# A change to a kernel

A Trainium2 kernel in Tile. Each change is traced through the code before it is run; then its result is given, and at the end why.

## The inputs

From the reference program:

~~~python
D_MODEL = 1024
BATCH = 1
SEQ = 256
DEPTH = 1
HEAD_DIM = 64
MOBA_HEADS = 8
MOBA_BLOCK = 256
MOBA_TOPK = 3
MOBA_Q_CHUNK = 8
DSA_HEADS = 8
DSA_TOPK = 256
DSA_Q_CHUNK = 16
IDX_HEADS = 8
IDX_DIM = 64
MEM_LEN = 256
X_HEADS = 4
X_HEAD_DIM = 128
ROPE_THETA = 10000.0
RMS_EPS = 1e-6
N_BRANCH = 3
MOBA_W = MOBA_HEADS * HEAD_DIM
DSA_W = DSA_HEADS * HEAD_DIM
X_W = X_HEADS * X_HEAD_DIM
IN_SIZES = (MOBA_W, MOBA_W, MOBA_W, MOBA_W, DSA_W, DSA_W, DSA_W, DSA_W,
            IDX_HEADS * IDX_DIM, IDX_DIM, IDX_HEADS, X_W, X_W, N_BRANCH * D_MODEL)
IN_WIDTH = 4 * MOBA_W + 4 * DSA_W + IDX_HEADS * IDX_DIM + IDX_DIM + IDX_HEADS + 2 * X_W + N_BRANCH * D_MODEL
kernel_name = 'hybrid_moba_dsa_xattn_gated_block'
NEG_INF = -jnp.inf
_drawn_inputs = setup_inputs
def setup_inputs(seed: int = 0) -> dict:
    key = jax.random.key(seed)
    ks = jax.random.split(key, 12)
    f32 = jnp.float32
    nrm = lambda k, shape, s: jax.random.normal(k, shape, f32) * s
    return {
        'x': nrm(ks[0], (BATCH, SEQ, D_MODEL), 1.0),
        'mem': nrm(ks[1], (BATCH, MEM_LEN, D_MODEL), 1.0),
        'g_in': 1.0 + nrm(ks[2], (DEPTH, D_MODEL), 0.02),
        'w_in': nrm(ks[3], (DEPTH, D_MODEL, IN_WIDTH), D_MODEL ** -0.5),
        'b_merge': nrm(ks[4], (DEPTH, N_BRANCH * D_MODEL), 0.1),
        'g_mem': 1.0 + nrm(ks[5], (DEPTH, D_MODEL), 0.02),
        'w_mem_kv': nrm(ks[6], (DEPTH, D_MODEL, 2 * X_W), D_MODEL ** -0.5),
        'w_up_moba': nrm(ks[7], (DEPTH, MOBA_W, D_MODEL), MOBA_W ** -0.5),
        'w_up_dsa': nrm(ks[8], (DEPTH, DSA_W, D_MODEL), DSA_W ** -0.5),
        'w_up_cross': nrm(ks[9], (DEPTH, X_W, D_MODEL), X_W ** -0.5),
        'w_out': nrm(ks[10], (DEPTH, D_MODEL, D_MODEL), D_MODEL ** -0.5),
        'g_final': 1.0 + nrm(ks[11], (D_MODEL,), 0.02),
    }
def setup_inputs(seed=0):
    import zlib
    import numpy as np
    out = dict(_drawn_inputs(seed))
    spreads = {}
    factors = {'g_in': 5.924, 'b_merge': 8.0, 'g_mem': 8.0, 'g_final': 2.828}
    for name, (base, spread) in spreads.items():
        noise = np.random.default_rng([zlib.crc32(name.encode()), seed]).standard_normal(out[name].shape)
        drawn = base * np.exp(spread * noise) if base else spread * noise
        out[name] = __import__('jax').numpy.asarray(drawn.astype(out[name].dtype))
    for name, factor in factors.items():
        out[name] = (out[name] * factor).astype(out[name].dtype)
    return out
~~~

## The kernel

This version passes the check below. Parts that the changes do not touch are left out, as marked.

~~~python
from collections import defaultdict
from contextlib import ExitStack, nullcontext
import concourse.bass as bass
import concourse.tile as tile
from concourse import mybir
from concourse._compat import with_exitstack
F32 = mybir.dt.float32
F32R = mybir.dt.float32r
AF = mybir.ActivationFunctionType
OP = mybir.AluOpType
AX = mybir.AxisListType
P = 128
S = 256
D = 1024
NK = D // P
NH = 8
HD = 64
XH = 4
TOPK = 64
EPS = 1e-6
NEG = -1e30
TAKEN = -3e38
IN_BLOCKS = [
# ... lines 24 to 43 left out
IN_BLOCKS = [
    (name + suffix, part)
    for name, parts in IN_BLOCKS
    for suffix, part in (
        (("", [(parts[0][0], P)]), ("+", [(parts[0][0] + P, P)]))
        if sum(c for _, c in parts) == 2 * P else (("", parts),)
    )
]
SPLIT_AHEAD = 3
LOAD_AHEAD = 6
WRAW = 4
WARM = 9
HALVED = 2
ORDER = (
    "mk0", "mk1", "i0", "dq0", "xq0", "i1", "dq1", "dk0", "dk1", "xk0", "xq1", "dv", "xk1",
    "xv", "mg0", "mg1", "dg0", "dg1", "xg0", "xg1", "l10", "l01", "l00", "u00", "l02", "u10",
    "l20", "l03", "u01", "u02", "l21", "u03", "u20", "l11", "u11", "l22", "l23", "u21", "l12",
    "l13", "u12", "u13", "u23", "u22",
)
LOAD_ROWS = -2
X_STATS = 6
IDX = (27, 29, 33.5)
TURNS = (('mq', 8.5, 15.5), ('mk', 13.5, 20.5), ('dq', 27, 30), ('dk', 34, 37.5))
M_PAIRS = ((23, 25.5), (24, 27.5), (26.5, 29.5), (29.5, 31.5))
D_PAIRS = ((43.5, 47.5), (47.5, 49), (52, 53.5), (54.5, 55.5))
X_HEADS = ((41.5, 44), (44.5, 46.5), (49, 51), (50.5, 52.5))
GATES = 59.5
LO_BEHIND = {29: "mpl0"}
MEM = (2, 7, 11, 15, 21.5)
def block_places(blocks, nk):
    places, at = {}, 0
    for name, parts in blocks:
        n = sum(c for _, c in parts)
        places[name] = (at, n)
        at += P * nk * n
    return places
class Steps:
    def __init__(self):
        self.steps = []
        self.side = defaultdict(list)
        self.first = {}
        self.end = {}
    def add(self, load, mm):
        self.steps.append((load, mm))
    def at(self, step, fn, *args):
        self.side[step].append((fn, args))
@with_exitstack
def hybrid_layer_kernel(
# ... lines 92 to 104 left out
):
    nc = tc.nc
    const = ctx.enter_context(tc.tile_pool(name="const", bufs=1))
    raws = ctx.enter_context(tc.tile_pool(name="raws", bufs=4))
    ws = ctx.enter_context(tc.tile_pool(name="ws", bufs=SPLIT_AHEAD + 2))
    work = ctx.enter_context(tc.tile_pool(name="work", bufs=2))
    keep = ctx.enter_context(tc.tile_pool(name="keep", bufs=1))
    psum = ctx.enter_context(tc.tile_pool(name="psum", bufs=1, space=bass.MemoryType.PSUM))
# ... lines 113 to 115 left out
    at = plan.at
    def k4(nm, dt=F32):
        return keep.tile([P, 4, S], dt, name=nm, tag="t4", bufs=6)
    cst = const.tile([P, 512], F32, name="cst")
    x_first = const.tile([P, S + 2 * NK + 24], F32, name="x_first")
    ones = const.tile([P, P], F32, name="ones")
    eps_t = const.tile([P, 1], F32, name="eps_t")
    tab = const.tile([P, 2, P], F32, name="tab")
    tabT = const.tile([P, 2, S], F32, name="tabT")
    bias_c = const.tile([P, 3 * P], F32, name="bias_c")
    iw = const.tile([P, 2, NH], F32, name="iw")
    rB = const.tile([P, S], F32, name="rB")
    mB = const.tile([P, S], F32, name="mB")
    xs_rstd = const.tile([P, 2], F32, name="xs_rstd")
    ident_r = const.tile([P, P], F32R, name="ident_r")
    x_rstd = const.tile([P, 2], F32, name="x_rstd")
    m_rstd = const.tile([P, 2], F32, name="m_rstd")
# ... lines 133 to 136 left out
    def load_act(src_t, gcol, nm, pair, queue=nc.sync):
        if pair == 0:
            acts[nm, "raw"] = raws.tile([P, NK, S], F32, name=f"{nm}T", tag="xr", bufs=1)
            acts[nm] = [
                keep.tile([P, NK, S], F32R, name=f"{nm}{p}", tag=f"{nm}{p}") for p in ("hi", "lo")
# ... lines 142 to 152 left out
    def split_act(raw, hi, lo, gcol, pair, nm):
        for j in range(2):
            k = 2 * pair + j
            g = x_first[:, S + gcol + k : S + gcol + k + 1]
            src = x_first[:, 0:S] if nm == "x" and k == 0 else raw[:, j, :]
            nc.scalar.activation(hi[:, k, :], src, AF.Copy, scale=g)
            nc.vector.scalar_tensor_tensor(
                lo[:, k, :], src, g, hi[:, k, :].bitcast(F32),
                op0=OP.mult, op1=OP.subtract,
            )
        if nm == "e":
            square_sum(raw, nm, pair)
    def square_sum(raw, nm, pair):
        sq = work.tile([P, 2, S], F32, name=f"{nm}sq{pair}", tag=("nat" if pair == 0 else "gate"),
                       bufs=3)
        nc.scalar.activation(sq, raw, AF.Square)
        if pair == 0:
            acts[nm, "sq"] = sq
        else:
            nc.vector.tensor_tensor(acts[nm, "sq"], acts[nm, "sq"], sq, op=OP.add)
    def row_sums(nm):
        ps = psum.tile([P, 512], F32, name=f"{nm}ss", tag="tp", bufs=1)
        for t in range(2):
            for j in range(2):
                nc.tensor.matmul(
                    ps[:, t : t + 1], acts[nm, "sq"][:, j, t * P : (t + 1) * P], ones[:, 0:1],
                    start=j == 0, stop=j == 1,
                )
        return ps[:, 0:2]
    def rsqrt(r, ss, nm):
        v, sd, e = (work.tile([P, 2], F32, name=f"{nm}n{i}", tag=f"n{i}") for i in range(3))
        nc.vector.tensor_scalar(v, ss, 1.0 / D, EPS, op0=OP.mult, op1=OP.add)
        nc.scalar.activation(sd, v, AF.Sqrt)
        nc.vector.reciprocal(r, sd)
        nc.vector.tensor_tensor(e, r, r, op=OP.mult)
        nc.vector.tensor_tensor(e, e, v, op=OP.mult)
        nc.vector.tensor_scalar(e, e, -0.5, 1.5, op0=OP.mult, op1=OP.add)
        nc.vector.tensor_tensor(r, r, e, op=OP.mult)
    loaded, halves = {}, {}
    last_hi = [None]
    def load_weights(s, j=None, queue=nc.sync):
        src, off, nk_all, n, k0, nk = plan.steps[s][0]
        if not j:
            loaded[s] = raws.tile([P, nk, n], F32, name=f"w{s}r", tag="wraw", bufs=WRAW)
        a, b = (0, nk) if j is None else (j, j + 1)
        v = bass.AP(
            tensor=src.tensor, offset=src.offset + off + (k0 + a) * n,
            ap=[[nk_all * n, P], [1, (b - a) * n]],
        )
        queue.dma_start(loaded[s][:, a:b, :].rearrange("p k n -> p (k n)"), v)
    marks = {}
    def split_weights(s):
        raw = loaded.pop(s)
        shape = list(raw.shape)
        hi = ws.tile(shape, F32R, name=f"w{s}h", tag="whi")
        lo = ws.tile(shape, F32R, name=f"w{s}l", tag="wlo")
        part = 1 if s < HALVED + 2 else shape[1]
        for j in range(0, shape[1], part):
            ks = slice(j, j + part)
            last_hi[0] = nc.scalar.copy(hi[:, ks, :], raw[:, ks, :]).ins
            with tc.issue_after(marks[LO_BEHIND[s]]) if s in LO_BEHIND else nullcontext():
                nc.vector.tensor_sub(lo[:, ks, :], raw[:, ks, :], hi[:, ks, :].bitcast(F32))
        halves[s] = (hi, lo)
    def product(ps, a, b, first, last):
        (ah, al), (bh, bl) = a, b
        nc.tensor.matmul(ps, ah, bh, start=first, stop=False)
        nc.tensor.matmul(ps, ah, bl, start=False, stop=False)
        nc.tensor.matmul(ps, al, bh, start=False, stop=last)
    accs = {}
    def acc_bank(nm):
        tag, bufs = {"mq1": ("sc", 2), "mk0": ("y", 1)}.get(nm[0:3], ("mm", 4))
        return psum.tile([P, 512], F32, name=f"{nm}ps", tag=tag, bufs=bufs)
    def acc_tiles(nm):
        accs[nm] = [acc_bank(f"{nm}_{t}") for t in range(2)]
    def gemm(nm, act, src, place, nk=NK):
        off, n = place
        plan.first[nm] = len(plan.steps)
        for k0 in range(0, nk, 2):
            def mm(w, half, k0=k0):
                if k0 + half == 0:
                    acc_tiles(nm)
                a = act()
                k = k0 + half
                for i, (p, q) in enumerate(((0, 0), (0, 1), (1, 0))):
                    for t in range(2):
                        nc.tensor.matmul(
                            accs[nm][t][:, :n], a[p](k, slice(t * P, (t + 1) * P)),
                            w[q][:, half, :], start=k + i == 0, stop=k + i == nk + 1,
                        )
            plan.add((src, off, nk, n, k0, 2), mm)
        plan.end[nm] = len(plan.steps)
    def products_t(ps, w, act, ks, nk, cols):
        a = act()
        for kk, k in enumerate(ks):
            product(
                ps, (w[0][:, kk, cols], w[1][:, kk, cols]),
                (a[0](k, slice(0, S)), a[1](k, slice(0, S))), k == 0, k == nk - 1,
            )
    def gemm_t(nm, act, src, off):
        plan.first[nm] = len(plan.steps)
        for f in range(2):
            def mm(w, half, f=f):
                if f + half == 0:
                    accs[nm] = acc_bank(nm).rearrange("p (f s) -> p f s", f=2)
                products_t(
                    accs[nm][:, f, :], [p[:, 4 * half : 4 * half + 4, :] for p in w],
                    act, range(4 * half, 4 * half + 4), NK, slice(0, P),
                )
            plan.add((src, off + f * P * NK * P, NK, P, 0, NK), mm)
        plan.end[nm] = len(plan.steps)
    def gemm_u(nm, act, src, off):
        plan.first[nm] = len(plan.steps)
        def mm(w, half):
            if half == 0:
                accs[nm] = acc_bank(nm).rearrange("p (f s) -> p f s", f=2)
            products_t(accs[nm][:, half, :], w, act, range(4), 4, slice(half * P, half * P + P))
        plan.add((src, off, 4, 2 * P, 0, 4), mm)
        plan.end[nm] = len(plan.steps)
    def gemm_kv(nm, off):
        for k0 in range(0, NK, 4):
            def mm(w, half, k0=k0):
                if k0 + half == 0:
                    accs[nm] = [acc_bank(f"{nm}_{f}")[:, 0:S] for f in range(2)]
                for f in range(2):
                    products_t(
                        accs[nm][f], [p[:, 2 * half : 2 * half + 2, :] for p in w], act_m,
                        range(k0 + 2 * half, k0 + 2 * half + 2), NK, slice(f * P, f * P + P),
                    )
            plan.add((w_kv, off, NK, 2 * P, k0, 4), mm)
        plan.end[nm] = len(plan.steps)
    def gemm_k(nm, act, src, place):
        off, n = place
        for k0 in range(0, NK, 2):
            def mm(w, half, k0=k0):
                if k0 + half == 0:
                    for hf in range(2):
                        accs[f"{nm}{hf}"] = [acc_bank(f"{nm}{hf}_{f}")[:, 0:S] for f in range(2)]
                for f in range(4):
                    products_t(
                        accs[f"{nm}{f // 2}"][f % 2], [p[:, half : half + 1, :] for p in w],
                        act, (k0 + half,), NK, slice(f * P, f * P + P),
                    )
            plan.add((src, off, NK, n, k0, 2), mm)
    def blocks_of(pair):
        return [lambda k, c, p=p: p[:, k, c] for p in pair]
    def act_x():
        return blocks_of(acts["x"])
    def act_m():
        return blocks_of(acts["e"])
    gated_y, u_split = {}, {}
    gemm("mv", act_x, w_in, in_places["mv"])
    gemm_k("mq", act_x, w_in, in_places["mq"])
    plan.steps = [plan.steps[4 * b + r] for r in range(4) for b in range(2)]
    plan.end.update({"mv": 7, "mq": 8, "mq0": 8, "mq1": 8})
    for nm in ORDER:
        if nm in ("i0", "i1", "dv"):
            gemm(nm, act_x, w_in, in_places[nm])
        elif nm == "xv":
            gemm(nm, act_m, w_kv, (P * NK * 512, 512))
        elif nm[0:2] == "xk":
            gemm_kv(nm, P * NK * 256 * int(nm[2]))
        elif nm[0] == "u":
            b, c = int(nm[1]), int(nm[2])
# ... lines 316 to 319 left out
    def rope(z, nh, t, r, nm):
        w = nh * HD
        t1 = work.tile([P, 512], F32, name=f"{nm}t1", tag="t1")
        t2 = work.tile([P, 512], F32, name=f"{nm}t2", tag="t2")
# ... lines 324 to 336 left out
    def nat_tile(nm):
        return work.tile([P, 512], F32, name=nm, tag="nat", bufs=3)
    idx = {}
    def idx_evac0():
        for t in range(2):
            idx["nat", t] = nat_tile(f"iq{t}")
            z = accs["i0"][t]
            rope(z[:, 0:256], 4, t, idx["nat", t][:, 0:256], f"i0{t}")
            nc.vector.tensor_scalar(
                iw[:, t, :], z[:, 256:264], x_rstd[:, t : t + 1], float(NH**-0.5),
                op0=OP.mult, op1=OP.mult,
            )
    def idx_evac1():
        for t in range(2):
            z = accs["i1"][t]
            rope(z[:, 0:256], 4, t, idx["nat", t][:, 256:512], f"i1{t}")
            ik = work.tile([P, HD], F32, name=f"ik{t}", tag="ik")
            rope(z[:, 256:320], 1, t, ik, f"ik{t}")
            qs = idx["qs", t] = k4(f"iqs{t}", F32R).rearrange("p a b -> p (a b)").rearrange(
                "p (h d) -> p h d", h=NH
            )
            ks = work.tile([P, 2, P], F32R, name=f"iks{t}", tag="iks")
            q3 = idx["nat", t].rearrange("p (h d) -> p h d", h=NH)
            nc.scalar.copy(qs[:, :, 0:HD], q3)
            nc.vector.tensor_sub(qs[:, :, HD:P], q3, qs[:, :, 0:HD].bitcast(F32))
            nc.scalar.copy(ks[:, 0, 0:HD], ik)
            nc.vector.tensor_sub(ks[:, 0, HD:P], ik, ks[:, 0, 0:HD].bitcast(F32))
            nc.gpsimd.tensor_copy(ks[:, 1, 0:HD], ks[:, 0, HD:P])
            nc.gpsimd.tensor_copy(ks[:, 1, HD:P], ks[:, 0, 0:HD])
            idx["ks", t] = ks
    def idx_transpose(t):
        if t == 0:
            idx["q"] = [k4(f"iqT{j}", F32R) for j in range(2)]
            idx["k"] = keep.tile([P, 2, S], F32R, name="ikT", tag="ikT")
            for nm in ("sel", "acc", "wk"):
                idx[nm] = keep.tile([P, 3 * P], F32, name=nm, tag=nm)
        tok = slice(t * P, (t + 1) * P)
        for j in range(2):
            tp = psum.tile([P, 4, P], F32R, name=f"iqt{t}{j}", tag="sc", bufs=2)
            for g in range(4):
                nc.tensor.transpose(tp[:, g, :], idx["qs", t][:, 4 * j + g, :], ident_r)
            nc.scalar.copy(idx["q"][j][:, :, tok], tp)
        tp = psum.tile([P, 2, S], F32R, name=f"ikt{t}", tag="tp", bufs=1)
        for j in range(2):
            nc.tensor.transpose(tp[:, j, 0:P], idx["ks", t][:, j, :], ident_r)
        nc.vector.tensor_copy(idx["k"][:, :, tok], tp[:, :, 0:P])
    PARTS = ((0, slice(0, P)), (1, slice(P, 3 * P)))
    def scores(tiles, nm, b):
        q, k = ([big[nm + x, p] for p in range(2)] for x in "qk")
        for q0, c, n in ((0, 0, P), (P, P, S)):
            for i, (qp, kp) in enumerate(((0, 0), (0, 1), (1, 0))):
                for e in range(2):
                    own = slice(HD * e, HD * e + HD)
                    nc.tensor.matmul(
                        tiles[e][:, c : c + n], q[qp][own, b, q0 : q0 + P], k[kp][own, b, 0:n],
                        start=i == 0, stop=i == 2,
                    )
    def idx_head(g):
        lg = psum.tile([P, 512], F32, name=f"lg{g}", tag="sc", bufs=2)
        q = idx["q"][g // 4][:, g % 4, :]
        for q0, q1, c, n in ((0, P, 0, P), (P, S, P, S)):
            for j in range(2):
                nc.tensor.matmul(
                    lg[:, c : c + n], q[:, q0:q1], idx["k"][:, j, 0:n], start=j == 0, stop=j == 1
                )
        rl = work.tile([P, 3 * P], F32, name=f"rl{g}", tag="ms")
        nc.scalar.activation(rl, lg[:, : 3 * P], AF.Relu, scale=HD**-0.5)
        acc = idx["acc"]
        for t, c in PARTS:
            nc.vector.scalar_tensor_tensor(
                acc[:, c], rl[:, c], iw[:, t, g : g + 1], (bias_c if g == 0 else acc)[:, c],
                op0=OP.mult, op1=OP.add,
            )
    def idx_round(r):
        src, wk = idx["acc" if r == 0 else "wk"], idx["wk"]
        m8 = [work.tile([P, 8], F32, name=f"m8_{r}{t}", tag="m8", bufs=4) for t in range(2)]
        for t, c in PARTS:
            nc.vector.max(m8[t], src[:, c])
        for t, c in PARTS:
            nc.vector.match_replace(
                out=wk[:, c], in_to_replace=m8[t], in_values=src[:, c], imm_value=TAKEN
            )
    def idx_select():
        sel = idx["sel"]
        nc.vector.tensor_scalar(sel, idx["wk"], TAKEN / 2, NEG, op0=OP.is_gt, op1=OP.mult)
        nc.vector.tensor_add(sel, sel, bias_c)
    big = {}
    def qk_evac(nm, hf):
        if hf == 0:
            big[nm] = k4(f"{nm}T")
        dst, z = big[nm][:, 2 * hf : 2 * hf + 2, :], accs[f"{nm}{hf}"]
        if nm == "mq":
            for f in range(2):
                nc.scalar.copy(dst[:, f, :], z[f])
        else:
            nc.scalar.copy(dst, z)
    def qk_swap(nm):
        sw = work.tile([P, 4, S], F32, name=f"{nm}sw", tag="sw", bufs=1)
        for p in range(0, P, 32):
            nc.sync.dma_start(sw[p : p + 32], big[nm][p ^ 32 : (p ^ 32) + 32])
        big[nm, "sw"] = sw
    def qk_rope(nm):
        q, sw = big[nm], big.pop((nm, "sw"))
        cos, sin = (tabT[:, j, :].unsqueeze(1).to_broadcast([P, 4, S]) for j in range(2))
        nc.vector.tensor_tensor(q, q, cos, op=OP.mult)
        nc.vector.tensor_tensor(sw, sw, sin, op=OP.mult)
        nc.vector.tensor_tensor(q, q, sw, op=OP.add)
    def qk_halves(nm):
        hi, lo = (
            keep.tile([P, 4, S], F32R, name=f"{nm}{p}", tag=f"{nm[1]}{p}") for p in ("hi", "lo")
        )
        nc.scalar.copy(hi, big[nm])
        nc.vector.tensor_sub(lo, big[nm], hi.bitcast(F32))
        big[nm, 0], big[nm, 1] = hi, lo
    def pair_rows(r):
        return r.unsqueeze(1).to_broadcast([P, 2, S])
    def xk_evac(hf):
        if hf == 0:
            big["xk"] = (k4("xkh", F32R), k4("xkl", F32R))
        kh, kl = (p[:, 2 * hf : 2 * hf + 2, :] for p in big["xk"])
        sk = work.tile([P, 2, S], F32, name=f"xk{hf}", tag="nat", bufs=3)
        for f in range(2):
            nc.vector.tensor_tensor(sk[:, f, :], accs[f"xk{hf}"][f], mB, op=OP.mult)
        nc.scalar.copy(kh, sk)
        nc.vector.tensor_sub(kl, sk, kh.bitcast(F32))
    def xq_evac(hf):
        if hf == 0:
            big["xq"] = raws.tile([P, 2, 4, S], F32R, name="xqT", tag="xr", bufs=1)
        z = accs[f"xq{hf}"]
        qh, ql = (big["xq"][:, p, 2 * hf : 2 * hf + 2, :] for p in range(2))
        nc.scalar.copy(qh, z)
        nc.vector.tensor_sub(ql, z, qh.bitcast(F32))
    def xv_evac():
        big["xv"] = [
            k4(nm, F32R).rearrange("p a b -> p (a b)").rearrange("p (t d) -> p t d", t=2)
            for nm in ("xvh", "xvl")
        ]
        for t in range(2):
            z, r = accs["xv"][t], m_rstd[:, t : t + 1]
            vh, vl = (p[:, t, :] for p in big["xv"])
            nc.scalar.activation(vh, z, AF.Copy, scale=r)
            nc.vector.scalar_tensor_tensor(
                vl, z, r, vh.bitcast(F32), op0=OP.mult, op1=OP.subtract
            )
    def v_evac(nm):
        big[nm] = keep.tile([P, 2, NH, 2, HD], F32R, name=nm, tag="vv")
        for t in range(2):
            z, r = accs[nm][t], x_rstd[:, t : t + 1]
            z = z.rearrange("p (h d) -> p h d", h=NH)
            vh, vl = (big[nm][:, t, :, p, :] for p in range(2))
            nc.scalar.activation(vh, z, AF.Copy, scale=r)
            nc.vector.scalar_tensor_tensor(
                vl, z, r, vh.bitcast(F32), op0=OP.mult, op1=OP.subtract
            )
    prs = {}
    def self_scores(nm, b, bias):
        tiles = [
            psum.tile([P, 512], F32, name=f"{nm}sc{2 * b + e}", tag="sc", bufs=2) for e in range(2)
        ]
        scores(tiles, nm, b)
        for hd, sc in zip((2 * b, 2 * b + 1), tiles):
            ms = work.tile([P, 3 * P], F32, name=f"{nm}ms{hd}", tag="ms")
            st = work.tile([P, 6], F32, name=f"{nm}st{hd}", tag="st", bufs=4)
            pr = work.tile([P, 4 * P], F32, name=f"{nm}pr{hd}", tag="pr", bufs=4)
            for t, c in PARTS:
                nc.vector.tensor_tensor_reduce(
                    out=ms[:, c], in0=sc[:, c], in1=bias()[:, c], op0=OP.add, op1=OP.min,
                    scale=-(HD**-0.5), scalar=3e38, accum_out=st[:, t : t + 1],
                )
                big["last_exp"] = nc.scalar.activation(
                    pr[:, c], ms[:, c], AF.Exp, bias=st[:, t : t + 1], scale=-1.0,
                    accum_out=st[:, 2 + t : 3 + t],
                )
            prs[nm, hd] = (pr, st)
    def self_scale(nm, hd):
        pr, st = prs[nm, hd]
        nc.vector.reciprocal(st[:, 4:6], st[:, 2:4])
        for t, c in PARTS:
            nc.gpsimd.tensor_scalar(
                pr[:, c], pr[:, c], st[:, 4 + t : 5 + t], 1.0, op0=OP.mult, op1=OP.mult
            )
    def self_transpose(nm, hd):
        pr, _ = prs.pop((nm, hd))
        ph, pl = prs[nm, "t", hd] = [
            work.tile([P, 3 * P], F32R, name=f"{nm}p{p}{hd}", tag=f"pt{p}") for p in "hl"
        ]
        tp = psum.tile([P, 512], F32, name=f"{nm}tp{hd}", tag="tp", bufs=1)
        for q in range(3):
            nc.tensor.transpose(tp[:, q * P : (q + 1) * P], pr[:, q * P : (q + 1) * P], ident)
        nc.scalar.copy(ph, tp[:, 0 : 3 * P])
        marks[f"{nm}pl{hd}"] = nc.vector.tensor_sub(pl, tp[:, 0 : 3 * P], ph.bitcast(F32)).ins
    def self_values(nm, hd):
        pt, v = prs.pop((nm, "t", hd)), big[nm + "v"]
# ... lines 530 to 532 left out
        if e == 0:
            big[nm + "ya"] = psum.tile([P, 2, S], F32, name=f"{nm}ya{b}", tag="y", bufs=1)
        ya = big[nm + "ya"][:, e, :]
        for k, o, c in ((0, slice(0, S), slice(0, S)), (1, slice(P, S), slice(S, 3 * P))):
            for i, p in enumerate(pt):
                nc.tensor.matmul(
                    ya[:, o], v[:, k, hd, :, :], p[:, c], start=k + i == 0, stop=k + i == 2
                )
        own, other = (slice(HD * i, HD * i + HD) for i in (e, 1 - e))
        y = big[nm + "y"][own, b, :]
        nc.scalar.copy(y, ya[other, :])
        nc.vector.tensor_tensor(y, y, ya[own, :], op=OP.add)
    def cross_scores(hd):
        sc = psum.tile([P, 2, S], F32, name=f"xsc{hd}", tag="sc", bufs=2)
        kT = [p[:, hd, :] for p in big["xk"]]
        for t in range(2):
            tok = slice(t * P, (t + 1) * P)
            product(sc[:, t, :], [big["xq"][:, p, hd, tok] for p in range(2)], kT, True, True)
        st = work.tile([P, 6], F32, name=f"xst{hd}", tag="st", bufs=4)
        nc.vector.tensor_reduce(st[:, 0:2], sc, axis=AX.X, op=OP.max, negate=True)
        nc.vector.tensor_tensor(st[:, 0:2], st[:, 0:2], xs_rstd, op=OP.mult)
        pr = work.tile([P, 4 * P], F32, name=f"xpr{hd}", tag="pr", bufs=4)
        pr3 = pr.rearrange("p (t c) -> p t c", t=2)
        for t in range(2):
            big["last_exp"] = nc.scalar.activation(
                pr3[:, t, :], sc[:, t, :], AF.Exp, bias=st[:, t : t + 1],
                scale=xs_rstd[:, t : t + 1], accum_out=st[:, 2 + t : 3 + t],
            )
        prs["x", hd] = (pr3, st)
    def cross_scale(hd):
        pr, st = prs["x", hd]
        nc.vector.reciprocal(st[:, 4:6], st[:, 2:4])
        for t in range(2):
            nc.scalar.activation(
                pr[:, t, :], pr[:, t, :], AF.Copy, scale=st[:, 4 + t : 5 + t]
            )
    def cross_transpose(hd):
        pr, _ = prs["x", hd]
        tp = psum.tile([P, 512], F32, name=f"xpt{hd}", tag="tp", bufs=1)
        for k in range(2):
            for t in range(2):
                c = k * S + t * P
                nc.tensor.transpose(tp[:, c : c + P], pr[:, t, k * P : (k + 1) * P], ident)
        ph = work.tile([P, 2, S], F32R, name=f"xph{hd}", tag="t1")
        pl = work.tile([P, 2, S], F32R, name=f"xpl{hd}", tag="gate", bufs=3)
# ... lines 578 to 581 left out
    def cross_values(hd):
        pt = prs.pop(("x", hd))
        if hd == 0:
            big["xy"] = keep.tile([P, NK, S], F32, name="yxT", tag="elo")
        ya = psum.tile([P, 512], F32, name=f"xya{hd}", tag="y", bufs=1)
        fs = slice(hd * P, (hd + 1) * P)
        for k in range(2):
            product(
                ya[:, 0:S], [p[:, k, fs] for p in big["xv"]], [p[:, k, :] for p in pt],
                k == 0, k == 1,
            )
        nc.vector.tensor_copy(big["xy"][:, hd, :], ya[:, 0:S])
    def gate_norm(nm, hf):
        zn = work.tile([P, 2, S], F32, name=f"{nm}zn{hf}", tag="nat", bufs=3)
        nc.vector.tensor_tensor(zn, accs[f"{nm}{hf}"], pair_rows(rB), op=OP.mult)
        big[nm, hf] = zn
    def gate_apply(nm, b, hf, yT):
# ... lines 599 to 603 left out
        sg = work.tile([P, 2, S], F32, name=f"{nm}sg{hf}", tag="t2")
# ... lines 605 to 611 left out
    def logit_evac(b, c):
        z = accs[f"l{b}{c}"]
        gt = work.tile([P, 2, S], F32, name=f"gt{b}{c}", tag="gate", bufs=3)
        nc.vector.tensor_tensor(gt, z, pair_rows(rB), op=OP.mult)
        for f in range(2):
            j = S + 2 * NK + 8 * b + 2 * c + f
            nc.scalar.activation(gt[:, f, :], gt[:, f, :], AF.Sigmoid, bias=x_first[:, j : j + 1])
        gts[b, c] = gt
        if (b, c) == (2, 3):
            nc.scalar.activation(ss[:, 7:8], gt[:, 1, 0:1], AF.Sqrt)
    def up_evac(b, c):
        gt, z = gts.pop((b, c)), accs[f"u{b}{c}"]
        if (b, c) == (0, 0):
            big["u"] = keep.tile([P, NK, S], F32, name="u", tag="ehi")
        u = big["u"][:, 2 * c : 2 * c + 2, :]
        nc.vector.tensor_tensor(u if b == 0 else gt, z, gt, op=OP.mult)
        if b:
            adder = nc.vector if (b, c) == (2, 3) else nc.gpsimd
            adder.tensor_tensor(u, u, gt, op=OP.add)
    def u_halves(c):
        us = k4(f"us{c}", F32R)
        u = big["u"][:, 2 * c : 2 * c + 2, :]
        nc.scalar.copy(us[:, 0:2, :], u)
        nc.vector.tensor_sub(us[:, 2:4, :], u, us[:, 0:2, :].bitcast(F32))
        u_split[c] = us
    ss = const.tile([P, 8], F32, name="ss")
    def load_tail():
        big["gf"] = gf = work.tile([P, D], F32, name="gf", tag="sw", bufs=1)
        nc.sync.dma_start(
            gf, bass.AP(tensor=g_final.tensor, offset=g_final.offset, ap=[[0, P], [1, D]])
        )
        big["xn"] = keep.tile([P, 2, D], F32, name="xn", tag="elo")
        for t in range(2):
            nc.sync.dma_start(big["xn"][:, t, :], x[t * P : (t + 1) * P, :])
    def out_acc(c, t, lo, hi):
        if lo and ("o", c, t) not in accs:
            accs["o", c, t] = psum.tile([P, 512], F32, name=f"o{c}{t}h", tag="sc", bufs=2)
        return accs["o", c, t][:, 0 : hi - lo] if lo else accs[f"o{c}"][t][:, lo:hi]
    def out_piece(c, t, q, w, lo, hi):
        us = u_split[q]
        tok = slice(t * P, (t + 1) * P)
        for kk in range(2):
            product(
                out_acc(c, t, lo, hi), (us[:, kk, tok], us[:, 2 + kk, tok]),
                (w[0][:, kk, lo:hi], w[1][:, kk, lo:hi]),
                q + kk == 0, (q, kk) == (3, 1),
            )
    def out_evac(c, t, lo, hi, col):
        xs = big["xn"][:, t, c * 512 + lo : c * 512 + hi]
        nc.vector.tensor_add(xs, out_acc(c, t, lo, hi), xs)
        junk = work.tile([P, 512], F32, name=f"junk{t}{c}{lo}", tag="t1")
        nc.scalar.activation(
            junk[:, 0 : hi - lo], xs, AF.Square, accum_out=ss[:, 4 * t + col : 4 * t + col + 1]
        )
        if c == 0:
            nc.gpsimd.tensor_tensor(xs, xs, big["gf"][:, 0:512], op=OP.mult)
    def out_partial(t, n):
        part = ss[:, 4 * t + 3 : 4 * t + 4]
        nc.vector.tensor_reduce(part, ss[:, 4 * t : 4 * t + n], axis=AX.X, op=OP.add)
        nc.vector.tensor_scalar(part, part, 1.0 / D, EPS, op0=OP.mult, op1=OP.add)
    def out_norm(t, n):
        fs = work.tile([P, 2], F32, name=f"fs{t}", tag="fs")
# ... lines 674 to 680 left out
        nc.scalar.activation(x0, x0, AF.Copy, scale=fs[:, 0:1])
# ... lines 682 to 686 left out
    def out_place(c, q):
        return (w_out, c * P * NK * 512, NK, 512, 2 * q, 2)
    for c in range(2):
        for q in range(2):
            def mm(w, half, c=c, q=q):
                if q + half == 0:
                    acc_tiles(f"o{c}")
                for lo, hi in ((0, 256), (256, 512)) if (c, half) == (1, 1) else ((0, 512),):
                    out_piece(c, half, q, w, lo, hi)
            plan.add(out_place(c, q), mm)
    tail_w = {}
    for c in range(2):
        for q in range(2, 4):
            def mm(w, half, c=c, q=q):
                if half:
                    return
                tail_w[c, q] = w
                out_piece(c, 0, q, w, 0, 512)
                if q == 3:
                    out_evac(c, 0, 0, 512, c)
                    if c == 0:
                        out_partial(0, 1)
                if (c, q) != (1, 3):
                    return
                out_norm(0, 1)
                for lo, hi, cc, col in ((0, 512, 0, 0), (0, 256, 1, 1), (256, 512, 1, 2)):
                    for q2 in range(2, 4):
                        out_piece(cc, 1, q2, tail_w[cc, q2], lo, hi)
                    out_evac(cc, 1, lo, hi, col)
                    if col == 1:
                        out_partial(1, 2)
                out_norm(1, 2)
            plan.add(out_place(c, q), mm)
    at(end["i0"], idx_evac0)
    at(end["i1"], idx_evac1)
    for t in range(2):
        at(IDX[0] + t, idx_transpose, t)
    for g in range(NH):
        at(IDX[1] + g / 2, idx_head, g)
    for r in range(TOPK // 8):
        at(IDX[2] + r, idx_round, r)
    at(IDX[2] + TOPK // 8, idx_select)
    for nm, swap, turn in TURNS:
        for hf in range(2):
            at(end[f"{nm}{hf}"], qk_evac, nm, hf)
        at(swap, qk_swap, nm)
        at(turn, qk_rope, nm)
        at(turn + 0.5, qk_halves, nm)
    at(end["mq"] + 0.5, v_evac, "mv")
    at(end["dv"], v_evac, "dv")
    def attend(nm, starts, bias):
        for b, (s0, s1) in enumerate(starts):
            at(s0, self_scores, nm, b, bias)
            for e in range(2):
                at(s0 + 0.5 + 0.5 * e, self_scale, nm, 2 * b + e)
                at(s1 + e, self_transpose, nm, 2 * b + e)
                at(s1 + 1 + e, self_values, nm, 2 * b + e)
    attend("m", M_PAIRS, lambda: bias_c)
    attend("d", D_PAIRS, lambda: idx["sel"])
    x_rows = []
    def load_rows():
        for t in range(2):
            rows = keep.tile([P, 4, S], F32, name=f"x_rows{t}", tag=("khi", "klo")[t])
            rows = rows.rearrange("p a b -> p (a b)")
            nc.sync.dma_start(rows, x[t * P : (t + 1) * P, :])
            x_rows.append(rows)
    def start_stats():
        sums = work.tile([P, 2], F32, name="xss", tag="xss", bufs=1)
        for t in range(2):
            junk = work.tile([P, D], F32, name=f"xjunk{t}", tag="sw", bufs=1)
            nc.scalar.activation(junk, x_rows[t], AF.Square, accum_out=sums[:, t : t + 1])
        rsqrt(x_rstd, sums, "x")
        nc.vector.tensor_scalar_mul(xs_rstd, x_rstd, float(P**-0.5))
        nc.vector.tensor_copy(ident_r, ident)
        for t in range(2):
            nc.vector.tensor_scalar_mul(tab[:, t, :], tab0[:, t, :], x_rstd[:, t : t + 1])
    def make_bias():
        nc.gpsimd.memset(bias_c[:, P : 2 * P], 0.0)
        nc.gpsimd.tensor_copy(bias_c[:, 0:P], causal)
        nc.gpsimd.tensor_copy(bias_c[:, 2 * P : 3 * P], causal)
    def rstd_rows(rstd, dst, nm):
        tp = psum.tile([P, 512], F32, name=f"{nm}t", tag="tp", bufs=1)
        for t in range(2):
            nc.tensor.transpose(
                tp[:, t * P : (t + 1) * P], rstd[:, t : t + 1].to_broadcast([P, P]), ident
            )
        nc.vector.tensor_copy(dst, tp[:, 0:S])
# ... lines 774 to 782 left out
    def mem_load(pair):
        mem_split[pair] = load_act(memT, NK, "e", pair)
    for pair, s0 in enumerate(MEM[0:4]):
        at(s0, mem_load, pair)
        at(s0 + 3, lambda p=pair: mem_split[p]())
    def mem_stats():
        rsqrt(m_rstd, row_sums("e"), "e")
    at(MEM[4], mem_stats)
    at(MEM[4] + 2, rstd_rows, m_rstd, mB, "mB")
    for hf in range(2):
# ... lines 793 to 795 left out
    for hd, (h0, h1) in enumerate(X_HEADS):
# ... lines 797 to 800 left out
    for b, nm in enumerate(("mg", "dg", "xg")):
        for hf in range(2):
# ... lines 803 to 815 left out
    warm = psum.tile([P, 512], F32, name="warm", tag="tp", bufs=1)
    for _ in range(WARM):
        nc.tensor.matmul(warm[:, 0:P], ones, ones, start=True, stop=True)
    first = [load_act(xT, 0, "x", 0)]
# ... lines 820 to 823 left out
    def load_late():
        with tc.issue_after(last_hi[0]):
            load_weights(3, queue=nc.scalar)
            first.append(load_act(xT, 0, "x", 2, nc.scalar))
        load_weights(4)
        load_weights(5)
        first.append(load_act(xT, 0, "x", 3))
# ... lines 831 to 852 left out
def kernel(x, mem, g_in, w_in, b_merge, g_mem, w_mem_kv, w_up_moba, w_up_dsa, w_up_cross, w_out,
# ... lines 854 to 857 left out
    def rows(w):
        return np.asarray(w).reshape(-1, P, w.shape[-1]).transpose(1, 0, 2)
    def blocks(w, parts):
        r = rows(w)
        return [
            np.concatenate([r[:, :, a : a + n] for a, n in p], axis=2).reshape(-1) for p in parts
        ]
# ... lines 865 to 872 left out
    half = np.tile(np.concatenate([-sin.T, sin.T]), (2, 1))
    consts[:, 512:1024] = np.concatenate([np.tile(cos.T, (4, 1)), half], axis=1)
# ... lines 875 to 899 left out
    args = [
        nc.dram_tensor(n, a.shape, mybir.dt.from_np(a.dtype), kind="ExternalInput").ap()
        for n, a in arrays.items()
    ]
    args.append(nc.dram_tensor("out", (S, D), F32, kind="ExternalOutput").ap())
# ... lines 905 to 909 left out
~~~

## The check

Each version is built for the chip and then run in the instruction-level simulator with its race detector on. The run must end, and the outputs must be finite and agree with the reference within bounds. A version can fail by a data race, a semaphore race, a deadlock, NaN or inf, wrong values, a read of memory that it has not written, or a refusal by the build. The simulator fills memory that was never written with NaN and refuses most reads of bytes that still belong to an earlier tile. Tile gives a tile its slot at its first write; tiles of one tag take their slots in the order in which the code first writes them, while other ready work may be reordered; a deadlock over slots is found when the kernel is built. The race detector takes semaphore waits and drains, with what follows from them, as order. Queue order serves between TensorE's matmuls and transposes, except in the row-tile case below; on another engine it does not order a compute instruction's write after an earlier compute instruction's read, whatever the distance. It also counts as data races, when nothing orders them, two engines on one PSUM bank and 32-partition quadrant, reads included; two matmuls from different row tiles of one tiling mode into one bank and quadrant; and two Pool instructions in which different Q7 cores both read or both write the same 16 partitions, the cores being counted from each operand's start partition. A wait on an engine's compute instruction covers its earlier compute instructions. Most reads of SBUF or PSUM bytes last written under another tensor's name are refused, padding included.

## Change 1, to the kernel above

~~~diff
--- before.py
+++ after.py
@@ -62,11 +62,11 @@
 )
 LOAD_ROWS = -2
 X_STATS = 6
-IDX = (27, 29, 33.5)
+IDX = (26, 29.5, 34)
 TURNS = (('mq', 8.5, 15.5), ('mk', 13.5, 20.5), ('dq', 27, 30), ('dk', 34, 37.5))
-M_PAIRS = ((23, 25.5), (24, 27.5), (26.5, 29.5), (29.5, 31.5))
-D_PAIRS = ((43.5, 47.5), (47.5, 49), (52, 53.5), (54.5, 55.5))
-X_HEADS = ((41.5, 44), (44.5, 46.5), (49, 51), (50.5, 52.5))
+M_HEADS = ((23, 25.5, 26.5, 27.5, 28.5), (28.5, 31, 32, 33, 34))
+D_HEADS = ((43.5, 47.5, 48.5, 49, 50), (52, 53.5, 54.5, 55.5, 56.5))
+X_HEADS = ((41.5, 44), (45, 46.5), (49, 51), (50.5, 52.5))
 GATES = 59.5
 LO_BEHIND = {29: "mpl0"}
 MEM = (2, 7, 11, 15, 21.5)
@@ -213,15 +213,17 @@
             with tc.issue_after(marks[LO_BEHIND[s]]) if s in LO_BEHIND else nullcontext():
                 nc.vector.tensor_sub(lo[:, ks, :], raw[:, ks, :], hi[:, ks, :].bitcast(F32))
         halves[s] = (hi, lo)
-    def product(ps, a, b, first, last):
+    def product(ps, a, b, first, last, shared=False):
         (ah, al), (bh, bl) = a, b
-        nc.tensor.matmul(ps, ah, bh, start=first, stop=False)
-        nc.tensor.matmul(ps, ah, bl, start=False, stop=False)
-        nc.tensor.matmul(ps, al, bh, start=False, stop=last)
+        nc.tensor.matmul(ps, ah, bh, start=first, stop=False, skip_group_check=shared)
+        nc.tensor.matmul(ps, ah, bl, start=False, stop=False, skip_group_check=shared)
+        nc.tensor.matmul(ps, al, bh, start=False, stop=last, skip_group_check=shared)
     accs = {}
     def acc_bank(nm):
-        tag, bufs = {"mq1": ("sc", 2), "mk0": ("y", 1)}.get(nm[0:3], ("mm", 4))
+        tag, bufs = {"mq1": ("sc", 3), "mk0": ("y", 1), "o1_": ("sc", 3)}.get(nm[0:3], ("mm", 3))
         return psum.tile([P, 512], F32, name=f"{nm}ps", tag=tag, bufs=bufs)
+    def pair_bank(nm):
+        return acc_bank(nm).rearrange("p (f s) -> p f s", f=2)
     def acc_tiles(nm):
         accs[nm] = [acc_bank(f"{nm}_{t}") for t in range(2)]
     def gemm(nm, act, src, place, nk=NK):
@@ -241,19 +243,20 @@
                         )
             plan.add((src, off, nk, n, k0, 2), mm)
         plan.end[nm] = len(plan.steps)
-    def products_t(ps, w, act, ks, nk, cols):
+    def products_t(ps, w, act, ks, nk, cols, f=None):
         a = act()
         for kk, k in enumerate(ks):
             product(
                 ps, (w[0][:, kk, cols], w[1][:, kk, cols]),
-                (a[0](k, slice(0, S)), a[1](k, slice(0, S))), k == 0, k == nk - 1,
+                (a[0](k, slice(0, S)), a[1](k, slice(0, S))), k == 0 and not f, k == nk - 1,
+                f is not None,
             )
     def gemm_t(nm, act, src, off):
         plan.first[nm] = len(plan.steps)
         for f in range(2):
             def mm(w, half, f=f):
                 if f + half == 0:
-                    accs[nm] = acc_bank(nm).rearrange("p (f s) -> p f s", f=2)
+                    accs[nm] = pair_bank(nm)
                 products_t(
                     accs[nm][:, f, :], [p[:, 4 * half : 4 * half + 4, :] for p in w],
                     act, range(4 * half, 4 * half + 4), NK, slice(0, P),
@@ -264,7 +267,7 @@
         plan.first[nm] = len(plan.steps)
         def mm(w, half):
             if half == 0:
-                accs[nm] = acc_bank(nm).rearrange("p (f s) -> p f s", f=2)
+                accs[nm] = pair_bank(nm)
             products_t(accs[nm][:, half, :], w, act, range(4), 4, slice(half * P, half * P + P))
         plan.add((src, off, 4, 2 * P, 0, 4), mm)
         plan.end[nm] = len(plan.steps)
@@ -272,11 +275,11 @@
         for k0 in range(0, NK, 4):
             def mm(w, half, k0=k0):
                 if k0 + half == 0:
-                    accs[nm] = [acc_bank(f"{nm}_{f}")[:, 0:S] for f in range(2)]
+                    accs[nm] = pair_bank(nm)
                 for f in range(2):
                     products_t(
-                        accs[nm][f], [p[:, 2 * half : 2 * half + 2, :] for p in w], act_m,
-                        range(k0 + 2 * half, k0 + 2 * half + 2), NK, slice(f * P, f * P + P),
+                        accs[nm][:, f, :], [p[:, 2 * half : 2 * half + 2, :] for p in w], act_m,
+                        range(k0 + 2 * half, k0 + 2 * half + 2), NK, slice(f * P, f * P + P), f,
                     )
             plan.add((w_kv, off, NK, 2 * P, k0, 4), mm)
         plan.end[nm] = len(plan.steps)
@@ -286,11 +289,11 @@
             def mm(w, half, k0=k0):
                 if k0 + half == 0:
                     for hf in range(2):
-                        accs[f"{nm}{hf}"] = [acc_bank(f"{nm}{hf}_{f}")[:, 0:S] for f in range(2)]
+                        accs[f"{nm}{hf}"] = pair_bank(f"{nm}{hf}")
                 for f in range(4):
                     products_t(
-                        accs[f"{nm}{f // 2}"][f % 2], [p[:, half : half + 1, :] for p in w],
-                        act, (k0 + half,), NK, slice(f * P, f * P + P),
+                        accs[f"{nm}{f // 2}"][:, f % 2, :], [p[:, half : half + 1, :] for p in w],
+                        act, (k0 + half,), NK, slice(f * P, f * P + P), f % 2,
                     )
             plan.add((src, off, NK, n, k0, 2), mm)
     def blocks_of(pair):
@@ -372,34 +375,46 @@
                 idx[nm] = keep.tile([P, 3 * P], F32, name=nm, tag=nm)
         tok = slice(t * P, (t + 1) * P)
         for j in range(2):
-            tp = psum.tile([P, 4, P], F32R, name=f"iqt{t}{j}", tag="sc", bufs=2)
+            tp = psum.tile([P, 4, P], F32R, name=f"iqt{t}{j}", tag="sc", bufs=3)
             for g in range(4):
                 nc.tensor.transpose(tp[:, g, :], idx["qs", t][:, 4 * j + g, :], ident_r)
             nc.scalar.copy(idx["q"][j][:, :, tok], tp)
-        tp = psum.tile([P, 2, S], F32R, name=f"ikt{t}", tag="tp", bufs=1)
-        for j in range(2):
-            nc.tensor.transpose(tp[:, j, 0:P], idx["ks", t][:, j, :], ident_r)
-        nc.vector.tensor_copy(idx["k"][:, :, tok], tp[:, :, 0:P])
+        if t == 1:
+            return
+        tp = psum.tile([P, 2, S], F32R, name="ikt", tag="tp", bufs=1)
+        for u in range(2):
+            for j in range(2):
+                nc.tensor.transpose(tp[:, j, u * P : u * P + P], idx["ks", u][:, j, :], ident_r)
+        nc.vector.tensor_copy(idx["k"], tp)
     PARTS = ((0, slice(0, P)), (1, slice(P, 3 * P)))
-    def scores(tiles, nm, b):
+    def scores(nm, g):
         q, k = ([big[nm + x, p] for p in range(2)] for x in "qk")
-        for q0, c, n in ((0, 0, P), (P, P, S)):
-            for i, (qp, kp) in enumerate(((0, 0), (0, 1), (1, 0))):
-                for e in range(2):
-                    own = slice(HD * e, HD * e + HD)
-                    nc.tensor.matmul(
-                        tiles[e][:, c : c + n], q[qp][own, b, q0 : q0 + P], k[kp][own, b, 0:n],
-                        start=i == 0, stop=i == 2,
-                    )
+        late, early = [], []
+        for e in range(2):
+            tag, bufs = ("sc", 3) if e == 0 else (("y", 1), ("mm", 3))[g]
+            late.append(psum.tile([P, 2, S], F32, name=f"{nm}sl{g}{e}", tag="sc", bufs=3))
+            early.append(
+                psum.tile([P, 4, P], F32, name=f"{nm}se{g}{e}", tag=tag, bufs=bufs)[:, 0:2, :]
+            )
+        for tiles, q0, n in ((early, 0, P), (late, P, S)):
+            for u in range(2):
+                for i, (qp, kp) in enumerate(((0, 0), (0, 1), (1, 0))):
+                    for e in range(2):
+                        own, b = slice(HD * e, HD * e + HD), 2 * g + u
+                        nc.tensor.matmul(
+                            tiles[e][:, u, :], q[qp][own, b, q0 : q0 + P], k[kp][own, b, 0:n],
+                            start=i == 0, stop=i == 2,
+                        )
+        return [(early[e][:, u, :], late[e][:, u, :]) for u in range(2) for e in range(2)]
     def idx_head(g):
-        lg = psum.tile([P, 512], F32, name=f"lg{g}", tag="sc", bufs=2)
+        lg = psum.tile([P, 512], F32, name=f"lg{g}", tag="sc", bufs=3)
         q = idx["q"][g // 4][:, g % 4, :]
         for q0, q1, c, n in ((0, P, 0, P), (P, S, P, S)):
             for j in range(2):
                 nc.tensor.matmul(
                     lg[:, c : c + n], q[:, q0:q1], idx["k"][:, j, 0:n], start=j == 0, stop=j == 1
                 )
-        rl = work.tile([P, 3 * P], F32, name=f"rl{g}", tag="ms")
+        rl = work.tile([P, 4 * P], F32, name=f"rl{g}", tag="pr", bufs=6)[:, 0 : 3 * P]
         nc.scalar.activation(rl, lg[:, : 3 * P], AF.Relu, scale=HD**-0.5)
         acc = idx["acc"]
         for t, c in PARTS:
@@ -425,11 +440,7 @@
         if hf == 0:
             big[nm] = k4(f"{nm}T")
         dst, z = big[nm][:, 2 * hf : 2 * hf + 2, :], accs[f"{nm}{hf}"]
-        if nm == "mq":
-            for f in range(2):
-                nc.scalar.copy(dst[:, f, :], z[f])
-        else:
-            nc.scalar.copy(dst, z)
+        nc.scalar.copy(dst, z)
     def qk_swap(nm):
         sw = work.tile([P, 4, S], F32, name=f"{nm}sw", tag="sw", bufs=1)
         for p in range(0, P, 32):
@@ -455,8 +466,7 @@
             big["xk"] = (k4("xkh", F32R), k4("xkl", F32R))
         kh, kl = (p[:, 2 * hf : 2 * hf + 2, :] for p in big["xk"])
         sk = work.tile([P, 2, S], F32, name=f"xk{hf}", tag="nat", bufs=3)
-        for f in range(2):
-            nc.vector.tensor_tensor(sk[:, f, :], accs[f"xk{hf}"][f], mB, op=OP.mult)
+        nc.vector.tensor_tensor(sk, accs[f"xk{hf}"], pair_rows(mB), op=OP.mult)
         nc.scalar.copy(kh, sk)
         nc.vector.tensor_sub(kl, sk, kh.bitcast(F32))
     def xq_evac(hf):
@@ -489,22 +499,17 @@
                 vl, z, r, vh.bitcast(F32), op0=OP.mult, op1=OP.subtract
             )
     prs = {}
-    def self_scores(nm, b, bias):
-        tiles = [
-            psum.tile([P, 512], F32, name=f"{nm}sc{2 * b + e}", tag="sc", bufs=2) for e in range(2)
-        ]
-        scores(tiles, nm, b)
-        for hd, sc in zip((2 * b, 2 * b + 1), tiles):
-            ms = work.tile([P, 3 * P], F32, name=f"{nm}ms{hd}", tag="ms")
-            st = work.tile([P, 6], F32, name=f"{nm}st{hd}", tag="st", bufs=4)
-            pr = work.tile([P, 4 * P], F32, name=f"{nm}pr{hd}", tag="pr", bufs=4)
-            for t, c in PARTS:
+    def self_scores(nm, g, bias):
+        for hd, parts in enumerate(scores(nm, g), 4 * g):
+            st = work.tile([P, 6], F32, name=f"{nm}st{hd}", tag="st", bufs=6)
+            pr = work.tile([P, 4 * P], F32, name=f"{nm}pr{hd}", tag="pr", bufs=6)
+            for (t, c), sc in zip(PARTS, parts):
                 nc.vector.tensor_tensor_reduce(
-                    out=ms[:, c], in0=sc[:, c], in1=bias()[:, c], op0=OP.add, op1=OP.min,
+                    out=pr[:, c], in0=sc, in1=bias()[:, c], op0=OP.add, op1=OP.min,
                     scale=-(HD**-0.5), scalar=3e38, accum_out=st[:, t : t + 1],
                 )
                 big["last_exp"] = nc.scalar.activation(
-                    pr[:, c], ms[:, c], AF.Exp, bias=st[:, t : t + 1], scale=-1.0,
+                    pr[:, c], pr[:, c], AF.Exp, bias=st[:, t : t + 1], scale=-1.0,
                     accum_out=st[:, 2 + t : 3 + t],
                 )
             prs[nm, hd] = (pr, st)
@@ -543,15 +548,15 @@
         nc.scalar.copy(y, ya[other, :])
         nc.vector.tensor_tensor(y, y, ya[own, :], op=OP.add)
     def cross_scores(hd):
-        sc = psum.tile([P, 2, S], F32, name=f"xsc{hd}", tag="sc", bufs=2)
+        sc = psum.tile([P, 2, S], F32, name=f"xsc{hd}", tag="sc", bufs=3)
         kT = [p[:, hd, :] for p in big["xk"]]
         for t in range(2):
             tok = slice(t * P, (t + 1) * P)
             product(sc[:, t, :], [big["xq"][:, p, hd, tok] for p in range(2)], kT, True, True)
-        st = work.tile([P, 6], F32, name=f"xst{hd}", tag="st", bufs=4)
+        st = work.tile([P, 6], F32, name=f"xst{hd}", tag="st", bufs=6)
         nc.vector.tensor_reduce(st[:, 0:2], sc, axis=AX.X, op=OP.max, negate=True)
         nc.vector.tensor_tensor(st[:, 0:2], st[:, 0:2], xs_rstd, op=OP.mult)
-        pr = work.tile([P, 4 * P], F32, name=f"xpr{hd}", tag="pr", bufs=4)
+        pr = work.tile([P, 4 * P], F32, name=f"xpr{hd}", tag="pr", bufs=6)
         pr3 = pr.rearrange("p (t c) -> p t c", t=2)
         for t in range(2):
             big["last_exp"] = nc.scalar.activation(
@@ -645,7 +650,7 @@
             nc.sync.dma_start(big["xn"][:, t, :], x[t * P : (t + 1) * P, :])
     def out_acc(c, t, lo, hi):
         if lo and ("o", c, t) not in accs:
-            accs["o", c, t] = psum.tile([P, 512], F32, name=f"o{c}{t}h", tag="sc", bufs=2)
+            accs["o", c, t] = psum.tile([P, 512], F32, name=f"o{c}{t}h", tag="sc", bufs=3)
         return accs["o", c, t][:, 0 : hi - lo] if lo else accs[f"o{c}"][t][:, lo:hi]
     def out_piece(c, t, q, w, lo, hi):
         us = u_split[q]
@@ -735,14 +740,14 @@
     at(end["mq"] + 0.5, v_evac, "mv")
     at(end["dv"], v_evac, "dv")
     def attend(nm, starts, bias):
-        for b, (s0, s1) in enumerate(starts):
-            at(s0, self_scores, nm, b, bias)
-            for e in range(2):
-                at(s0 + 0.5 + 0.5 * e, self_scale, nm, 2 * b + e)
-                at(s1 + e, self_transpose, nm, 2 * b + e)
-                at(s1 + 1 + e, self_values, nm, 2 * b + e)
-    attend("m", M_PAIRS, lambda: bias_c)
-    attend("d", D_PAIRS, lambda: idx["sel"])
+        for g, (s0, *turns) in enumerate(starts):
+            at(s0, self_scores, nm, g, bias)
+            for i, s1 in enumerate(turns):
+                at(s0 + 0.5 + 0.5 * i, self_scale, nm, 4 * g + i)
+                at(s1, self_transpose, nm, 4 * g + i)
+                at(s1 + 1, self_values, nm, 4 * g + i)
+    attend("m", M_HEADS, lambda: bias_c)
+    attend("d", D_HEADS, lambda: idx["sel"])
     x_rows = []
     def load_rows():
         for t in range(2):
~~~

### Trace

1. Hunks in order.
- Constants: IDX becomes (26, 29.5, 34); the head schedule goes to groups of four; X_HEADS[1] starts at 45.
- `product` gains `skip_group_check`.
- `acc_bank`: "sc" 3 slots, "mm" 3, "o1_" goes to "sc"; new `pair_bank` [P,2,256].
- `products_t`: start is `k == 0 and not f`.
- `gemm_t`, `gemm_u`: rename only. `gemm_kv`, `gemm_k`: two groups share one bank.
- `idx_transpose`: t == 1 returns early; t == 0 transposes `idx["ks", u]` for both u.
- `scores`: four PSUM tiles per group.
- `idx_head`: `rl` moves to tag "pr".
- `qk_evac`, `xk_evac`: one instruction over the pair bank.
- `self_scores`: Exp in place in `pr`; "st" and "pr" get 6 slots.
- `cross_scores`, `out_acc`, `attend`: bufs and schedule.

2. PSUM total: sc 3 + mm 3 + y 1 + tp 1 = 8 banks. Each new tile is 512 fp32, one bank. It fits.

3. Shared banks in `gemm_k`: at k=0, f=0 starts on mq0 columns 0:256 and clears the bank's bits. f=1 has no start, finds clear bits on 256:512, and overwrites, then accumulates. f=2 starts in the other bank, mq1. For k=1..7 nothing starts. The Trainium skill, PSUM — Partial Sum Buffer, names this idiom: start only on the first matmul in the bank, disjoint columns. `gemm_kv` has the same form, f=0 then f=1. In `gemm_t` f is None, and group 0 ends before group 1 starts. The sums are right.

4. Step numbering. mv/mq take steps 0-7. `gemm_t` takes 2 steps, `gemm` 4, `gemm_kv` 2, `gemm_u` 1 (the branch for the remaining names is left out; `qk_evac` reading `accs` as a pair points to `gemm_t`). This gives mk0 8-9, mk1 10-11, i0 12-15, dq0 16-17, xq0 18-19, i1 20-23, dq1 24-25, dk0 26-27, dk1 28-29, xk0 30-31, xq1 32-33, dv 34-37, xk1 38-39, xv 40-43, mg0 44-45, mg1 46-47, dg0 48-49, dg1 50-51, xg0 52-53, xg1 54-55, l10 56-57. This agrees with xk0 following MEM[4]+2 = 23.5 and dq swapping at 27 after end 26.

5. Is `idx["ks", 1]` written before step 26? `idx_evac1` at end["i1"] = 24 writes both t, tag "iks" with 2 slots. The ikt tile is written as `tp[:, j, u*P : u*P+P]` for u, j in 0..1, which is all 512 columns, before the full copy. Closed.

6. "mm" with 3 slots, early part. mv_0, mv_1, mq0 take three slots; mq1 is in sc, mk0 in y. mk1 (step 10) needs a release: `qk_evac` mq at 8 and `v_evac` at 8.5, neither needing later matmuls. i0 takes two slots at 12 while mk1 is evacuated at 12. dq0 (16) follows `idx_evac0` at 16. i1 needs two at 20: dq0 was freed at 18, xq0 is evacuated in left-out lines. dv, xv and xk each find at most one predecessor whose evacuation is scheduled at its end. No cycle shows.

7. `scores` g=0 at step 23. Write order: early0 (sc), early1 (y), late0 (sc), late1 (sc): exactly three sc slots. mq1 was freed at 8 and mk0 at 10. e=0 and e=1 are different row tiles and write different tiles, so different banks. Within a tile, u=0 finishes (i=0..2) before u=1 starts; the start clears bits, not data. Only VectorE reads these banks. Heads: list order is (u, e), hd = 4g+2u+e, b = 2g+u = hd//2, e = hd%2, as before.

8. g=0 of "d" at 43.5 takes y. Its previous user must be released by earlier code. `cross_values(0)` is scheduled in left-out lines near 44-45, after it. The m-group's last ya is at 35. Release of early1 needs the reductions of heads 1 and 3, which need "pr" slots. For "m" g=1 (28.5) early1 is in mm beside dk0 (freed 28) and dk1: fits. At 52, "d" g=1: the gates mg0.. are released by `gate_norm`, whose schedule is left out. `gate_norm` only needs a "nat" slot.

9. "pr" with 6 slots, m-phase. pr0-3 at 23 are released at transposes 25.5, 26.5, 27.5, 28.5. At 28.5 pr4-7 are written: live pr3 plus four is 5. In `attend`, g=0's transpose at 28.5 is registered before g=1's scores anyway. pr4-7 are released at 31, 32, 33, 34. `rl` runs g=0..7 at 29.5..33: four pr plus two free slots, each rl released by its own VectorE `scalar_tensor_tensor`. It rotates. `bias_c` and `iw` are written earlier. `lg` in sc: late tiles are released by reductions at 28.5, which have their slots.

10. "pr", later phase. xpr0 at 41.5 (released ~44). d pr0-3 at 43.5: 5 live. xpr1 at 45: xpr0 has been transposed at 44, so 5 live; released 46.5. d releases at 47.5, 48.5, 49, 50. xpr2 at 49, xpr3 at 50.5, released 51 and 52.5. d pr4-7 at 52: xpr3 plus four is 5. No overflow. "st" follows: released at the scale steps, s0+0.5..s0+2, 6 slots suffice.

11. `idx["sel"]` is read at 43.5. Heads end at 33, rounds run 34-41, `idx_select` at 42. It is written first. `big["dq", p]` halves at 30.5 and dk at 38 reuse tags qhi/khi; the last m scores are at 28.5, earlier than 30.5. `big["dv"]` reuses "vv" at 38; m values end at 35. Mark "mpl0" is set at 25.5, before the split of step 29 if that split is issued three ahead at 26; the turn 25.5 is unchanged.

12. y slot: `ya` for a pair is written at e=0 and e=1. m: values at 26.5, 27.5, 28.5, 29.5; g=1's early1 is in mm, so nothing claims y between 28.5 and 29.5. d: 48.5, 49.5, 50, 51, then 54.5, 55.5, 56.5, 57.5. A `cross_values` between a pair's two writes would wait for y while the second write sits behind it. With h1 = 44, 46.5, 51, 52.5 and values 1.5 steps later (schedule left out): 45.5, 48, 52.5, 54, all outside the pairs. Closed on the printed numbers as far as they go.

13. Tail: o1_0, o1_1 and o11h take three sc slots; `out_piece` with lo=256, t=1 creates one extra tile only. o0 takes two mm slots, leaving one for the last u gemm, whose `up_evac` does not need o0. Logit evacuation needs "gate" slots (3), unchanged; with one fewer mm slot, l tiles still release in code order.

14. In-place operands: the reduce writes `pr[:, c]` from PSUM with one PSUM input; shapes 128 and 256 match PARTS. Exp is elementwise in place, and Tile orders it. `pair_rows(mB)` is SBUF beside one PSUM input. `rl` slices 384 of 512 columns, and only those are read.

15. SBUF change per partition: pr +2×2048, st +2×32, ms −2×1536: about +1.1 KiB. The total cannot be formed from the printed lines.

16. Weighing: no fault is certain. Possible ones, in order: a slot cycle on mm or y through left-out gate and cross schedules, then SBUF space. The riskiest new access is the start-less first matmul into the second half of a pair bank, closed by `k == 0 and not f` with f=0 issued first. The forecast is a pass.

Verdict before the run: it passes the check (chance of passing: 66 in 100).

### Result

The version passed the check.

## Why change 1 passed

A near version failed with a data race:

~~~text
PsumBankConflict: PSUM bank conflict (core 0): PE WRITE(mse0_869) and the earlier PE WRITE(mse0_869) both use PSUM bank 6, partitions 0-31, and nothing orders them: the earlier instruction is PE instruction #446 and engine PE is only synchronized with PE instructions through #417. PSUM collision: two Tensor Engine matmuls from different row tiles (stationary operands at SBUF partitions 64 and 0, tiling mode 64x128) write the same PSUM bank quadrant (partitions 0-127 and 0-127) without ordering. The PE array runs different row tiles of one tiling mode concurrently; on trn2 this is NRT error 1004 (PSUM_COLLISION) at 4 or more fp32 columns per matmul and silently wrong sums at 1-2 columns.
[cut]
~~~

From that version to this one:

~~~diff
--- before.py
+++ after.py
@@ -390,22 +390,21 @@
     def scores(nm, g):
         q, k = ([big[nm + x, p] for p in range(2)] for x in "qk")
-        late = [
-            psum.tile([P, 2, S], F32, name=f"{nm}sl{g}{e}", tag="sc", bufs=3) for e in range(2)
-        ]
-        early = psum.tile([P, 2, 2, P], F32, name=f"{nm}se{g}", tag="sc", bufs=3)
-        for turn in range(2):
+        late, early = [], []
+        for e in range(2):
+            tag, bufs = ("sc", 3) if e == 0 else (("y", 1), ("mm", 3))[g]
+            late.append(psum.tile([P, 2, S], F32, name=f"{nm}sl{g}{e}", tag="sc", bufs=3))
+            early.append(
+                psum.tile([P, 4, P], F32, name=f"{nm}se{g}{e}", tag=tag, bufs=bufs)[:, 0:2, :]
+            )
+        for tiles, q0, n in ((early, 0, P), (late, P, S)):
             for u in range(2):
                 for i, (qp, kp) in enumerate(((0, 0), (0, 1), (1, 0))):
-                    for e in (1, 0):
+                    for e in range(2):
                         own, b = slice(HD * e, HD * e + HD), 2 * g + u
-                        if turn == e:
-                            out, q0, n = late[e][:, u, :], P, S
-                        else:
-                            out, q0, n = early[:, u, e, :], 0, P
                         nc.tensor.matmul(
-                            out, q[qp][own, b, q0 : q0 + P], k[kp][own, b, 0:n],
+                            tiles[e][:, u, :], q[qp][own, b, q0 : q0 + P], k[kp][own, b, 0:n],
                             start=i == 0, stop=i == 2,
                         )
-        return [(early[:, u, e, :], late[e][:, u, :]) for u in range(2) for e in range(2)]
+        return [(early[e][:, u, :], late[e][:, u, :]) for u in range(2) for e in range(2)]
     def idx_head(g):
         lg = psum.tile([P, 512], F32, name=f"lg{g}", tag="sc", bufs=3)
~~~

The riskiest place is `scores`. Here `own = slice(HD * e, HD * e + HD)` puts the stationary operand at partition 0 for e=0 and 64 for e=1, which are two row tiles. The Trainium skill, "PSUM — Partial Sum Buffer", says different row tiles may not write one bank at once and that software must order them. The message states the same rule.

The near version had one tile, `early = psum.tile([P, 2, 2, P], ...)`, named `mse0` for group 0. With `turn == e` selecting `late`, e=1 wrote `early` in turn 0 and e=0 wrote it in turn 1. Only queue order lay between them. The message shows this: two PE writes of `mse0_869` in bank 6, operands at partitions 64 and 0, the earlier being #446, synchronized only through #417. The pair is likely a turn-0 e=1 write and the first turn-1 e=0 write.

This version creates `early` and `late` inside `for e in range(2)` and writes `tiles[e][:, u, :]`, so each bank sees one row tile. The kernel before the change was protected the same way, by `tiles[e]`. The fourth bank comes from `(("y", 1), ("mm", 3))[g]`, since "sc" holds three: 3 + 3 + 1 + 1 = 8 banks. On the chip this version is not run.

The trace in hindsight. Step 7 decided it: e=0 and e=1 "write different tiles, so different banks", with three sc slots plus y. Step 16 ranked the start-less matmul into a pair bank as riskiest; the near version's run points to `scores` instead. Step 4's numbering assumed the left-out branch uses `gemm_t`. Steps 6, 8, 10, 12 and 13 rested on left-out schedules for evacuations, gates and cross heads; step 12 guessed the `cross_values` times. The pass settles the doubts of step 16: the build found no slot cycle on mm or y, and the 1088 extra bytes per partition of step 15 fit. The pair-bank sums also agreed with the reference in the simulator.

To carry over. When a change repacks matmul outputs into fewer PSUM tiles, list for each tile the start partition of every stationary operand that writes it. Writers from different row tiles of one tiling mode (here partitions 0 and 64) into one bank and quadrant need a wait or an explicit drain between them, or else a tile each, because queue order does not separate them.
